# A change to a kernel

A Trainium2 kernel in Tile for eight cores. Each change is traced through the code before it is run; then its result is given, and at the end why.

## The inputs

From the reference program:

~~~python
D_MODEL = 2048
BATCH = 1
SEQ = 256
DEPTH = 1
N_MEM = 256
MLSTM_WIDTH = D_MODEL // 2
MLSTM_HEADS = 4
MLSTM_HEAD_DIM = MLSTM_WIDTH // MLSTM_HEADS
MLSTM_CHUNK = 64
CONV_WIDTH = 4
ATTN_WIDTH = D_MODEL - MLSTM_WIDTH
ATTN_HEAD_DIM = 128
ATTN_HEADS = ATTN_WIDTH // ATTN_HEAD_DIM
DILATED_PATTERNS = ((128, 1), (512, 4), (2048, 16))
ATTN_BLOCK = 128
REL_BUCKETS = 32
REL_MAX_DISTANCE = 2048
XATTN_HEADS = 4
XATTN_HEAD_DIM = D_MODEL // XATTN_HEADS
FFN_HIDDEN = -(-8 * D_MODEL // (3 * 256)) * 256
DEEPNORM_ALPHA = (2 * DEPTH) ** 0.25
DEEPNORM_BETA = (8 * DEPTH) ** -0.25
LN_EPS = 1e-5
IN_SPLITS = (MLSTM_WIDTH, MLSTM_WIDTH, MLSTM_WIDTH, MLSTM_WIDTH, MLSTM_HEADS, MLSTM_HEADS,
             ATTN_WIDTH, ATTN_WIDTH, ATTN_WIDTH)
IN_WIDTH = sum(IN_SPLITS)
kernel_name = "hymba_mlstm_dilated_attn_deepnorm"
_drawn_inputs = setup_float32
def setup_float32(seed: int = 0) -> dict:
    key = jax.random.key(0)
    ks = jax.random.split(key, 24)
    nrm = lambda k, shape, scale: jax.random.normal(k, shape, jnp.float32) * scale
    beta = DEEPNORM_BETA
    col_scales = (1.0, 1.0, beta, 1.0, 1.0, 1.0, 1.0, 1.0, beta)
    col_scale = jnp.concatenate([jnp.full((n,), s, jnp.float32) for n, s in zip(IN_SPLITS, col_scales)])
    x = nrm(ks[0], (BATCH, SEQ, D_MODEL), 1.0)
    mem = nrm(ks[1], (BATCH, N_MEM, D_MODEL), 1.0)
    w_in = nrm(ks[2], (DEPTH, D_MODEL, IN_WIDTH), D_MODEL ** -0.5) * col_scale
    forget_init = jnp.tile(jnp.linspace(3.0, 6.0, MLSTM_HEADS, dtype=jnp.float32)[None], (DEPTH, 1))
    gate_b = jnp.concatenate([nrm(ks[3], (DEPTH, MLSTM_HEADS), 0.1),
                              forget_init + nrm(ks[4], (DEPTH, MLSTM_HEADS), 0.1)], axis=-1)
    conv_w = nrm(ks[5], (DEPTH, CONV_WIDTH, 2 * MLSTM_WIDTH), CONV_WIDTH ** -0.5)
    conv_b = nrm(ks[6], (DEPTH, 2 * MLSTM_WIDTH), 0.02)
    mh_g = 1.0 + nrm(ks[7], (DEPTH, MLSTM_WIDTH), 0.02)
    rel_bias = nrm(ks[8], (REL_BUCKETS, ATTN_HEADS), 0.5)
    w_out = nrm(ks[9], (DEPTH, D_MODEL, D_MODEL), D_MODEL ** -0.5) * beta
    xq = nrm(ks[10], (DEPTH, D_MODEL, D_MODEL), D_MODEL ** -0.5)
    xk = nrm(ks[11], (DEPTH, D_MODEL, D_MODEL), D_MODEL ** -0.5)
    xv = nrm(ks[12], (DEPTH, D_MODEL, D_MODEL), D_MODEL ** -0.5) * beta
    xo = nrm(ks[13], (DEPTH, D_MODEL, D_MODEL), D_MODEL ** -0.5) * beta
    w1 = nrm(ks[14], (DEPTH, D_MODEL, FFN_HIDDEN), D_MODEL ** -0.5)
    w3 = nrm(ks[15], (DEPTH, D_MODEL, FFN_HIDDEN), D_MODEL ** -0.5)
    w2 = nrm(ks[16], (DEPTH, FFN_HIDDEN, D_MODEL), FFN_HIDDEN ** -0.5) * beta
    ln_g = 1.0 + nrm(ks[17], (DEPTH, 3, D_MODEL), 0.02)
    ln_b = nrm(ks[18], (DEPTH, 3, D_MODEL), 0.02)
    return {"x": x, "mem": mem, "w_in": w_in, "gate_b": gate_b, "conv_w": conv_w, "conv_b": conv_b,
            "mh_g": mh_g, "rel_bias": rel_bias, "w_out": w_out, "xq": xq, "xk": xk, "xv": xv,
            "xo": xo, "w1": w1, "w3": w3, "w2": w2, "ln_g": ln_g, "ln_b": ln_b}
def setup_float32(seed=0):
    import zlib
    import numpy as np
    out = dict(_drawn_inputs(seed))
    spreads = {}
    factors = {'conv_b': 8.0, 'mh_g': 8.0, 'rel_bias': 3.089}
    for name, (base, spread) in spreads.items():
        noise = np.random.default_rng([zlib.crc32(name.encode()), seed]).standard_normal(out[name].shape)
        drawn = base * np.exp(spread * noise) if base else spread * noise
        out[name] = __import__('jax').numpy.asarray(drawn.astype(out[name].dtype))
    for name, factor in factors.items():
        out[name] = (out[name] * factor).astype(out[name].dtype)
    return out
def setup_inputs():
    return {k: jnp.asarray(v).astype(jnp.bfloat16) for k, v in setup_float32(0).items()}
~~~

## The kernel

This version passes the check below. Parts that the changes do not touch are left out, as marked.

~~~python
import math
import numpy as np
import ml_dtypes
from concourse import bass, mybir
from concourse.libnrt import PhysicalAddress, get_dma_mask_from_physical, logical_to_physical_core_id
BF = mybir.dt.bfloat16
F32 = mybir.dt.float32
ALU = mybir.AluOpType
ACT = mybir.ActivationFunctionType
AX = mybir.AxisListType
ALPHA = 2.0 ** 0.25
EPS = 1e-5
GROUPS = [list(range(8))]
ALL8 = ("core_a", "core_b", "hbm")
def input_shard_spec():
    return {
        "rel_bias": (None, ALL8),
        "w_out": (None, None, ALL8),
        "xk": (None, None, ALL8),
        "xv": (None, None, ALL8),
        "xo": (None, None, ALL8),
        "w1": (None, None, ALL8),
        "w3": (None, None, ALL8),
        "w2": (None, ALL8, None),
    }
def _buckets():
    d = np.arange(256)
    f = np.maximum(d, 1).astype(np.float32)
    lb = 16 + (np.log(f / np.float32(16)) / np.float32(math.log(128.0)) * np.float32(16)).astype(np.int32)
    return np.where(d < 16, d, np.minimum(lb, 31))
def _tables():
    bk = _buckets()
    onehot = np.zeros((32, 384), np.float32)
# ... lines 34 to 43 left out
    maskln = np.where(cnt > 0, np.log(np.maximum(cnt, 1.0)), -30000.0).astype(np.float32)
    uu = np.arange(384)[None, :]
    tri = (p <= uu - 128).astype(np.float32)
    ident = np.eye(128, dtype=np.float32)
    anti = ident[::-1].copy()
    hi = maskln.astype(ml_dtypes.bfloat16)
    lo = (maskln - hi.astype(np.float32)).astype(ml_dtypes.bfloat16)
    bfc = np.concatenate([ident, anti, tri], axis=1).astype(ml_dtypes.bfloat16)
    return np.concatenate([hi, lo], axis=1), bfc, onehot.astype(ml_dtypes.bfloat16)
def kernel(tc, ins, outs):
    nc = tc.nc
    out = outs[0]
    pid = nc.partition_id()
    hd = pid // 2
    jj = pid % 2
    mask_np, bfc_np, onehot_np = _tables()
    mask_d = nc.inline_tensor(mask_np, name="c_mask")
    bfc_d = nc.inline_tensor(bfc_np, name="c_bf")
    onehot_d = nc.inline_tensor(onehot_np, name="c_onehot")
    wrow_d = nc.dram_tensor("wrow_scratch", [1, 384], BF)
    from contextlib import ExitStack
    with ExitStack() as es:
        sb = es.enter_context(tc.sbuf_pool(name="sb", bufs=1))
        big = es.enter_context(tc.sbuf_pool(name="big", bufs=1))
        wk = es.enter_context(tc.sbuf_pool(name="wk", bufs=2))
        pacc = es.enter_context(tc.psum_pool(name="pacc", bufs=3))
        ptp = es.enter_context(tc.psum_pool(name="ptp", bufs=2))
        pst = es.enter_context(tc.psum_pool(name="pst", bufs=2))
        pkv = es.enter_context(tc.psum_pool(name="pkv", bufs=1))
        def kvs(shape, dt=F32):
            return pkv.tile(shape, dt, name="kv", tag="kv")
        def acc(shape, dt=F32):
            return pacc.tile(shape, dt, name="acc", tag="acc")
        def tps(shape, dt=BF):
            return ptp.tile(shape, dt, name="tp", tag="tp")
        def sps(shape, dt=F32):
            return pst.tile(shape, dt, name="st", tag="st")
        kP = sb.tile([128, 2, 2, 256], BF, name="kP")
        vP = sb.tile([128, 2, 2, 256], BF, name="vP")
        bufP = [sb.tile([128, 2048], BF, name=f"bufP{H}") for H in range(2)]
        bufQ = [sb.tile([128, 2048], BF, name=f"bufQ{H}") for H in range(2)]
        bufF = sb.tile([128, 4096], BF, name="bufF")
        stB = [sb.tile([8, 256], F32, name=f"stB{H}") for H in range(2)]
        rG = sb.tile([128, 4], F32, name="rG")
        yAll = [b[:].rearrange("p (r f) -> p r f", r=8) for b in bufP]
        x1All = [b[:].rearrange("p (r k t) -> p r k t", r=8, k=2) for b in bufP]
        x2All = x1All
        oAll = [b[:].rearrange("p (r d t) -> p r d t", r=8, d=4) for b in bufQ]
        a2a = [b[:].rearrange("p (r f) -> p r f", r=8) for b in bufQ]
        fin = [bufF[:, H * 2048:(H + 1) * 2048].rearrange("p (r f) -> p r f", r=8) for H in range(2)]
        rM = bufF[:, 0:2316]
        shared = [t[:] for t in (kP, vP, bufF, rG, *bufP, *bufQ, *stB)]
        names = ["m0", "m1", "m2", "m3", "m4", "k", "v"]
        names += [f"{n}{H}" for n in ("y", "s0", "x1", "o", "s1", "x2", "a", "f") for H in range(2)]
        cc = es.enter_context(tc.collective(replica_groups=GROUPS, shared_outs=shared, sems=len(names)))
        sem_of = dict(zip(names, cc.sems))
        def gather(key, dst, src, pattern):
            inc = cc.remote_dma_broadcast_einops(dst, src, remote_sem=sem_of[key], repeat=pattern)
            cc.wait_inc(sem_of[key], inc, acquire=[dst])
        def pair_send(key, moves, acquire, to_self=False):
            sem = sem_of[key]
            incs = set()
            for arm in tc.SwitchCoreId([mybir.EngineType.Pool], n=128):
                rank = arm.logical % 8
                inc = 0
                for to in (rank ^ 1, rank) if to_self else (rank ^ 1,):
                    phys = logical_to_physical_core_id(arm.logical - rank + to, arm.node_id_4)
                    pa = PhysicalAddress.from_phys(phys, node_id=arm.node_id_4)
                    mask = get_dma_mask_from_physical(int(arm) % 128, phys)
                    for dst, src in moves(rank % 2):
                        cc.remote_dma(dst, src, remote_sem=sem, pid=pa.pnc, routing_id=pa.rid, dma_engine_mask=mask)
                        inc += bin(mask).count("1")
                incs.add(inc)
            (inc,) = incs
            cc.wait_inc(sem, inc, acquire=acquire)
        x_d = ins["x"][0]
        mem_d = ins["mem"][0]
        wi = ins["w_in"][0]
        bfc = sb.tile([128, 640], BF, name="bfc")
        nc.scalar.dma_start(out=bfc[:], in_=bfc_d[:, :])
        ident = bfc[:, 0:128]
        anti = bfc[:, 128:256]
        trib = bfc[:, 384:512]
        xr = big.tile([128, 2, 1024], BF, name="xr", offset=28800)
        for H in range(2):
            nc.sync.dma_start(out=xr[:, H, :], in_=x_d[H * 128:(H + 1) * 128, bass.ds(jj * 1024, 1024)])
        flight = []
        def load(out, in_):
            inst = nc.sync.dma_start(out=out, in_=in_)
            inst = getattr(inst, "ins", inst)
            if len(flight) >= 4:
                tc.add_manual_dep(
                    inst, flight[-4].name, mybir.DependencyInfo(mybir.DependencyClass.Sync, mybir.DependencyReason.DATA), reason="paced loads"
                )
            flight.append(inst)
        def wload(name, src, cols, n, **kw):
            chunks = src.shape[0] // 128
            t = big.tile([128, chunks, cols], BF, name=name, **kw)
            v = src.rearrange("(c p) f -> p c f", p=128)
            for i in range(n):
                sl = slice(i * chunks // n, (i + 1) * chunks // n)
                load(t[:, sl, :], v[:, sl, :])
            return t
        def half(name, col, cols, n, **kw):
            return wload(name, wi[bass.ds(jj * 1024, 1024), col if isinstance(col, slice) else bass.ds(col, cols)], cols, n, **kw)
        wkm = half("wkm", hd * 256 + 1024, 256, 2, offset=0)
        wg = half("wg", slice(4096, 4104), 8, 1, offset=28672)
        wqm = half("wqm", hd * 256, 256, 2, offset=4096)
        rows = sb.tile([15, 256], BF, name="rows")
        cw, cb = ins["conv_w"][0], ins["conv_b"]
        nc.scalar.dma_start(out=rows[0:4, :], in_=cw[:, bass.ds(hd * 256, 256)])
        nc.scalar.dma_start(out=rows[4:5, :], in_=cb[:, bass.ds(hd * 256, 256)])
        nc.scalar.dma_start(out=rows[5:9, :], in_=cw[:, bass.ds(hd * 256 + 1024, 256)])
        nc.scalar.dma_start(out=rows[9:10, :], in_=cb[:, bass.ds(hd * 256 + 1024, 256)])
        nc.scalar.dma_start(out=rows[10:11, :], in_=ins["mh_g"][:, bass.ds(hd * 256, 256)])
        nc.scalar.dma_start(out=rows[11:13, :], in_=ins["ln_g"][0, 0:2, bass.ds(pid * 256, 256)])
        nc.scalar.dma_start(out=rows[13:15, :], in_=ins["ln_b"][0, 0:2, bass.ds(pid * 256, 256)])
        onehot = sb.tile([32, 384], BF, name="onehot")
        nc.gpsimd.dma_start(out=onehot[:], in_=onehot_d[:, :])
        relb = sb.tile([32, 1], BF, name="relb")
        nc.gpsimd.dma_start(out=relb[:], in_=ins["rel_bias"][:, :])
        gb = sb.tile([1, 8], BF, name="gb")
        nc.scalar.dma_start(out=gb[:], in_=ins["gate_b"][:, :])
        mask = sb.tile([128, 2, 256], BF, name="mask")
        nc.gpsimd.dma_start(out=mask[:], in_=mask_d.rearrange("p (a f) -> p a f", a=2))
# ... lines 169 to 173 left out
        memr = big.tile([128, 2, 2048], BF, name="memr", offset=41216)
        memv = mem_d.rearrange("(b p) f -> p b f", p=128)
        for b in range(2):
            for q in range(2):
                load(memr[:, b, q * 1024:(q + 1) * 1024], memv[:, b, q * 1024:(q + 1) * 1024])
        wxk = wload("wxk", ins["xk"][0], 256, 4, offset=57600)
        wxv = wload("wxv", ins["xv"][0], 256, 4, offset=65792)
        xo_r = sb.tile([128, 2, 256], BF, name="xo_r")
        nc.sync.dma_start(out=xo_r[:], in_=x_d[:, bass.ds(pid * 256, 256)].rearrange("(b p) f -> p b f", p=128))
        rows2 = sb.tile([32, 128], BF, name="rows2")
        nc.sync.dma_start(out=rows2[0:16, :], in_=ins["ln_g"][0, 2, :].rearrange("(c p) -> c p", p=128))
        nc.sync.dma_start(out=rows2[16:32, :], in_=ins["ln_b"][0, 2, :].rearrange("(c p) -> c p", p=128))
        wout = wload("wout", ins["w_out"][0], 256, 4, offset=73984)
        wxq = wload("wxq", ins["xq"][0][:, bass.ds(hd * 512, 512)], 512, 8, offset=82176)
        wxo = wload("wxo", ins["xo"][0], 256, 4, offset=98560)
        ones_bf = sb.tile([128, 128], BF, name="ones_bf")
        nc.vector.memset(ones_bf[:], 1.0)
        ones_w = sb.tile([128, 256], BF, name="ones_w")
        nc.vector.memset(ones_w[:], 1.0)
        half_bf = sb.tile([1, 128], BF, name="half_bf")
        nc.vector.memset(half_bf[:], 0.5)
        inv_bf = sb.tile([128, 128], BF, name="inv_bf")
        nc.vector.memset(inv_bf[:], 1.0 / 2048.0)
        ones_f = sb.tile([128, 128], F32, name="ones_f")
        nc.vector.memset(ones_f[:], 1.0)
        inv_f = sb.tile([8, 128], F32, name="inv_f")
        nc.vector.memset(inv_f[:], 1.0 / 2048.0)
        Tf = sb.tile([128, 512], F32, name="Tf")
        nc.vector.tensor_copy(Tf[:, 0:384], bfc[:, 256:640])
        nc.vector.tensor_copy(Tf[:, 384:512], ident)
        T = Tf[:, 0:384]
        identf = Tf[:, 384:512]
        I32 = mybir.dt.int32
        def rstd(pool, dst, var):
            shp = list(var.shape)
            t = pool.tile(shp, F32, name="rs_t")
            nc.vector.tensor_scalar(dst.bitcast(I32), var.bitcast(I32), -0.5, float(0x5F3759DF), op0=ALU.mult, op1=ALU.add)
            for _ in range(2):
                nc.vector.tensor_tensor(t[:], dst, dst, op=ALU.mult)
                nc.vector.scalar_tensor_tensor(t[:], t[:], -0.5, var, op0=ALU.mult, op1=ALU.mult)
                nc.vector.scalar_tensor_tensor(dst, t[:], 1.5, dst, op0=ALU.add, op1=ALU.mult)
        mxs = es.enter_context(ExitStack())
        mx_ = mxs.enter_context(tc.sbuf_pool(name="mx", bufs=1))
        mw = mxs.enter_context(tc.sbuf_pool(name="mw", bufs=2))
        warm = mx_.tile([128, 512], BF, name="warm")
        nc.vector.memset(warm[:], 0.0)
        wps = kvs([128, 512])
        for i in range(9):
            nc.tensor.matmul(wps[:], warm[:, 0:128], warm[:], start=(i == 0), stop=(i == 8))
        xT = big.tile([128, 8, 2, 132], BF, name="xT", offset=32896)
        nc.vector.memset(xT[:, :, 0, 0:4], 0.0)
        for H in range(2):
            tp = tps([128, 8, 128])
            for i in range(8):
                nc.tensor.transpose(tp[:, i, :], xr[:, H, i * 128:(i + 1) * 128], ident)
            if H == 0:
                nc.vector.tensor_copy(xT[:, :, H, 4:132], tp[:])
# ... lines 231 to 233 left out
        xW = big.tile([128, 2, 8, 2, 64], BF, name="xW", offset=37120)
# ... lines 235 to 237 left out
        cols = sb.tile([128, 2, 15], F32, name="cols")
        tp = tps([128, 2, 16])
# ... lines 240 to 242 left out
        dg = mx_.tile([128, 2, 2, 5, 128], BF, name="dg")
# ... lines 244 to 247 left out
        mhg = mx_.tile([128, 2], F32, name="mhg")
        nc.vector.tensor_scalar(mhg[:], cols[:, :, 10], 0.5, None, op0=ALU.mult)
        Town = mx_.tile([128, 2, 2, 64], F32, name="Town")
# ... lines 251 to 255 left out
        wr = sb.tile([1, 384], BF, name="wr")
        nc.vector.tensor_copy(wr[:], wr_ps[:])
        nc.gpsimd.dma_start(out=wrow_d[:, :], in_=wr[:])
        btr = sb.tile([128, 256], BF, name="btr")
        toep = bass.AP(tensor=wrow_d, offset=0, ap=[[1, 128], [1, 256]])
        nc.gpsimd.dma_start(out=btr[:], in_=toep)
        sM = mx_.tile([128, 2316], BF, name="sM")
        own = mx_.tile([128, 1292], BF, name="own")
        LK, LQ, LA, LV, LVM, LO, LEND = 0, 512, 780, 1292, 1548, 2060, 2316
        OQ, OA, OV, OO = 0, 268, 780, 1036
        ps = acc([128, 2, 2, 128])
# ... lines 267 to 277 left out
        sG = mx_.tile([128, 4], F32, name="sG")
# ... lines 279 to 302 left out
        ps = acc([128, 2, 2, 128])
# ... lines 304 to 312 left out
        ps = acc([128, 2, 256])
# ... lines 314 to 318 left out
        ps = acc([128, 2, 256])
# ... lines 320 to 324 left out
        ysend = mx_.tile([128, 2, 256], BF, name="ysend")
        g = mx_.tile([128, 2, 2], F32, name="g")
        nc.vector.tensor_tensor(g[:].rearrange("p a b -> p (a b)"), sG[:], rG[:], op=ALU.add)
        ab = mx_.tile([128, 2], F32, name="ab")
# ... lines 329 to 331 left out
        nlf = mx_.tile([128, 2], F32, name="nlf")
# ... lines 333 to 340 left out
        Mb = mx_.tile([128, 256], F32, name="Mb")
        nc.vector.tensor_tensor_scan(Mb[:], cps[:], warm[:, 0:256], 0.0, op0=ALU.max, op1=ALU.max)
        negM = mx_.tile([128, 2, 64], F32, name="negM")
# ... lines 344 to 354 left out
        acol = mx_.tile([128, 2], F32, name="acol")
        nc.vector.tensor_tensor(acol[:], aps[:, 0:2], g[:, :, 0], op=ALU.add)
        em = mx_.tile([128, 1], F32, name="em")
        nc.scalar.activation(em[:], aps[:, 2:3], ACT.Exp)
        D = mx_.tile([128, 192], F32, name="D")
# ... lines 360 to 365 left out
        kmT = mx_.tile([128, 2, 256], BF, name="kmT")
        qmT = mx_.tile([128, 2, 2, 64], BF, name="qmT")
# ... lines 368 to 376 left out
        th = mx_.tile([128, 2, 256], BF, name="th_k")
# ... lines 378 to 386 left out
        thq = mx_.tile([128, 2, 2, 64], BF, name="th_q")
# ... lines 388 to 390 left out
        sw = mx_.tile([128, 2, 128], BF, name="sw")
# ... lines 392 to 399 left out
        qkT = mx_.tile([128, 2, 256], BF, name="qkT")
        nc.vector.tensor_tensor(qkT[:].rearrange("p a b -> p (a b)"), own[:, OA:OV], rM[:, LA:LV], op=ALU.add)
        qaT, kaT = qkT[:, 0], qkT[:, 1]
        for H in range(2):
# ... lines 404 to 410 left out
            mx = mw.tile([128, 1], F32, name="att_mx")
            nc.vector.tensor_reduce(mx[:], s[:, 0:n], axis=AX.X, op=ALU.max, negate=True)
            pr = mw.tile([128, 256], BF, name="att_p")
            sm = mw.tile([128, 1], F32, name="att_sm")
            nc.scalar.activation(pr[:, 0:n], s[:, 0:n], ACT.Exp, bias=mx[:], accum_out=sm[:])
            rc = mw.tile([128, 1], F32, name="att_rc")
# ... lines 417 to 421 left out
            pT = mw.tile([128, 2, 128], BF, name="att_pT")
# ... lines 423 to 433 left out
        tho = mx_.tile([128, 256], BF, name="tho")
# ... lines 435 to 442 left out
        dn = mx_.tile([128, 4], F32, name="dn")
# ... lines 444 to 446 left out
        bst = mx_.tile([128, 6], F32, name="bst")
        nc.vector.bn_stats(bst[:], nps[:, 0:256])
        mv = mx_.tile([128, 2], F32, name="mv")
# ... lines 450 to 452 left out
        hn = mx_.tile([128, 256], BF, name="hn")
        nc.vector.tensor_scalar(hn[:], nps[:, 0:256], mv[:, 0:1], dn[:, 3:4], op0=ALU.subtract, op1=ALU.mult)
        ym = mx_.tile([128, 256], BF, name="ym")
        nc.vector.scalar_tensor_tensor(ym[:], tho[:], 1.0, hn[:], op0=ALU.add, op1=ALU.mult)
        tp = tps([128, 2, 2, 64])
        for e in range(2):
            nc.tensor.transpose(tp[:, e, :, :].rearrange("p a b -> p (a b)"), ym[:, e * 128:(e + 1) * 128], ident)
        for e in range(2):
            nc.vector.tensor_scalar(ysend[:, :, 128 + e * 64:192 + e * 64], tp[:, e, :, :], mhg[:, e:e + 1], None, op0=ALU.mult)
        for H in range(2):
            gather(f"y{H}", yAll[H], ysend[:, H, :], "R p f -> S p R f")
        mxs.close()
        lt = es.enter_context(tc.sbuf_pool(name="lt", bufs=2, reuse_waits="tile"))
        memT = big.tile([128, 16, 256], BF, name="memT", offset=49408)
        for b in range(2):
            for gq in range(2):
                tp = kvs([128, 8, 128], BF)
                for i in range(8):
                    c = gq * 8 + i
                    nc.tensor.transpose(tp[:, i, :], memr[:, b, c * 128:(c + 1) * 128], ident)
                dst = memT[:, gq * 8:gq * 8 + 8, b * 128:(b + 1) * 128]
                if gq == 0:
                    nc.scalar.copy(dst, tp[:])
                else:
                    nc.vector.tensor_copy(dst, tp[:])
        ksend = sb.tile([128, 2, 256], BF, name="ksend")
        for d in range(2):
            ps = kvs([128, 256])
            for c in range(16):
                nc.tensor.matmul(ps[:], wxk[:, c, d * 128:(d + 1) * 128], memT[:, c, :], start=(c == 0), stop=(c == 15))
            nc.scalar.copy(ksend[:, d, :], ps[:])
        pair_send("k", lambda j: [(kP[:, j], ksend[:])], [kP[:]], to_self=True)
        vsend = sb.tile([128, 2, 256], BF, name="vsend")
        for b in range(2):
            ps = kvs([128, 256])
            for c in range(16):
                nc.tensor.matmul(ps[:], memT[:, c, b * 128:(b + 1) * 128], wxv[:, c, :], start=(c == 0), stop=(c == 15))
            nc.scalar.copy(vsend[:, b, :], ps[:])
        pair_send("v", lambda j: [(vP[:, j], vsend[:])], [vP[:]], to_self=True)
        xres = sb.tile([128, 2, 2, 128], BF, name="xres")
        tp = tps([128, 2, 2, 128])
        for k in range(2):
            for H in range(2):
                nc.tensor.transpose(tp[:, k, H, :], xo_r[:, H, k * 128:(k + 1) * 128], ident)
        nc.vector.tensor_copy(xres[:], tp[:])
        cols2 = sb.tile([128, 32], F32, name="cols2")
        tp = tps([128, 32])
        nc.tensor.transpose(tp[:], rows2[:], ident[0:32, 0:32])
        nc.vector.tensor_copy(cols2[:], tp[:])
        w1 = wload("w1t", ins["w1"][0], 704, 16, offset=0)
        w3 = wload("w3t", ins["w3"][0], 704, 16, offset=22528)
        w2 = big.tile([128, 6, 2048], BF, name="w2t", offset=45056)
        nc.vector.memset(w2[64:128, 5, :], 0.0)
        for i in range(5):
            for q in range(2):
                sl = slice(q * 1024, (q + 1) * 1024)
                load(w2[:, i, sl], ins["w2"][0][i * 128:(i + 1) * 128, sl])
        load(w2[0:64, 5, :], ins["w2"][0][640:704, :])
        def norm_stats(l, H, resid, ps):
            xp = wk.tile([128, 2, 2, 128], BF, name="xp")
            nc.vector.scalar_tensor_tensor(xp[:, 0], resid, ALPHA, ps[:], op0=ALU.mult, op1=ALU.add)
            nc.scalar.activation(xp[:, 1], xp[:, 0], ACT.Square)
            sp_ = sps([1, 2, 128])
            for k in range(2):
                nc.tensor.matmul(sp_[:], ones_bf[:, 0:1], xp[:, :, k, :], start=(k == 0), stop=(k == 1))
            st = wk.tile([1, 256], F32, name="st_send")
            nc.vector.tensor_copy(st[:], sp_[:].rearrange("p a b -> p (a b)"))
            gather(f"s{l}{H}", stB[H][:], st[:], "R p f -> S (R p) f")
            return xp
        def norm_apply(l, H, xp):
            mp = kvs([128, 2, 128])
            nc.tensor.matmul(mp[:], inv_f[:], stB[H][:], start=True, stop=True)
            ms = wk.tile([128, 2, 128], F32, name="ms")
            nc.vector.tensor_copy(ms[:], mp[:])
            var = wk.tile([128, 128], F32, name="var")
            nc.vector.tensor_tensor(var[:], ms[:, 0, :], ms[:, 0, :], op=ALU.mult)
            nc.vector.tensor_tensor(var[:], ms[:, 1, :], var[:], op=ALU.subtract)
            nc.vector.tensor_scalar(var[:], var[:], 0.0, EPS, op0=ALU.max, op1=ALU.add)
            rs = wk.tile([128, 128], F32, name="rs")
            rstd(wk, rs[:], var[:])
            t = wk.tile([128, 2, 128], F32, name="xn")
            nc.vector.tensor_tensor(t[:], xp[:, 0], ms[:, 0:1, :].broadcast_to([128, 2, 128]), op=ALU.subtract)
            nc.vector.tensor_tensor(t[:], t[:], rs[:].unsqueeze(1).broadcast_to([128, 2, 128]), op=ALU.mult)
            xs = sb.tile([128, 2, 128], BF, name=f"xs{l}{H}")
            for k in range(2):
                nc.vector.tensor_scalar(xs[:, k, :], t[:, k, :], cols[:, k, 11 + l:12 + l], cols[:, k, 13 + l:14 + l], op0=ALU.mult, op1=ALU.add)
            gather(f"x{l + 1}{H}", x1All[H], xs[:], "R p a f -> S p R a f")
            return xs
        def stage_wout(H):
            ps = acc([128, 2, 128])
            y = yAll[H]
            for k in range(2):
                i = 0
                for r in range(8):
                    nc.tensor.matmul(ps[:, k, :], wout[:, 8 + r, k * 128:(k + 1) * 128], y[:, r, 0:128], start=(i == 0), stop=False)
                    i += 1
                for h in range(4):
                    for e in range(2):
                        nc.tensor.matmul(
                            ps[:, k, :], wout[:, h * 2 + e, k * 128:(k + 1) * 128],
                            y[:, 2 * h:2 * h + 2, 128 + e * 64:192 + e * 64], start=False, stop=(i == 15),
                        )
                        i += 1
            return norm_stats(0, H, xres[:, :, H, :], ps)
        def stage_xattn(H):
            x1 = x1All[H]
            qp = acc([128, 4, 64])
            for d in range(4):
                for c in range(16):
                    nc.tensor.matmul(
                        qp[:, d, :], wxq[:, c, d * 128:(d + 1) * 128], x1[:, c // 2, c % 2, bass.ds(jj * 64, 64)],
                        start=(c == 0), stop=(c == 15),
                    )
            qT = lt.tile([128, 4, 64], BF, name="xqT")
            nc.scalar.activation(qT[:], qp[:], ACT.Copy, scale=512.0 ** -0.5)
            sp_ = acc([64, 256])
            for d in range(4):
                nc.tensor.matmul(sp_[:], qT[:, d, :], kP[:, d // 2, d % 2, :], start=(d == 0), stop=(d == 3))
            mx = lt.tile([64, 1], F32, name="x_mx")
            nc.vector.tensor_reduce(mx[:], sp_[:], axis=AX.X, op=ALU.max, negate=True)
            pr = lt.tile([64, 256], BF, name="x_p")
            sm = lt.tile([64, 1], F32, name="x_sm")
            nc.scalar.activation(pr[:], sp_[:], ACT.Exp, bias=mx[:], accum_out=sm[:])
            rc = lt.tile([64, 1], F32, name="x_rc")
            nc.vector.reciprocal(rc[:], sm[:])
            nc.vector.tensor_scalar(pr[:], pr[:], rc[:], None, op0=ALU.mult)
            tp = tps([128, 2, 64])
            for b in range(2):
                nc.tensor.transpose(tp[:, b, :], pr[:, b * 128:(b + 1) * 128], ident[0:64, 0:64])
            pT = lt.tile([128, 2, 64], BF, name="x_pT")
            nc.vector.tensor_copy(pT[:], tp[:])
            op_ = acc([128, 4, 64])
            for d in range(4):
                for b in range(2):
                    nc.tensor.matmul(
                        op_[:, d, :], vP[:, d // 2, b, (d % 2) * 128:(d % 2) * 128 + 128],
                        pT[:, b, :], start=(b == 0), stop=(b == 1),
                    )
            os_ = lt.tile([128, 4, 64], BF, name="osend")
            nc.scalar.copy(os_[:], op_[:])
            gather(f"o{H}", oAll[H], os_[:], "R p a f -> S p R a f")
        def stage_xo(H, x1s):
            o = oAll[H]
            ps = acc([128, 2, 128])
            for k in range(2):
                i = 0
                for h in range(4):
                    for d in range(4):
                        nc.tensor.matmul(
                            ps[:, k, :], wxo[:, h * 4 + d, k * 128:(k + 1) * 128], o[:, 2 * h:2 * h + 2, d, :],
                            start=(i == 0), stop=(i == 15),
                        )
                        i += 1
            return norm_stats(1, H, x1s[:], ps)
        def stage_ffn(H):
            x2 = x2All[H]
            hT = lt.tile([128, 6, 128], BF, name="hT")
            nc.vector.memset(hT[64:128, 5, :], 0.0)
            for t0 in (0, 2, 4):
                ps = acc([128, 2, 2, 128])
                for t in (t0, t0 + 1):
                    for wi_, w in ((0, w1), (1, w3)):
                        m = 128 if t < 5 else 64
                        for c in range(16):
                            nc.tensor.matmul(
                                ps[0:m, wi_, t - t0, :], w[:, c, t * 128:t * 128 + m], x2[:, c // 2, c % 2, :],
                                start=(c == 0), stop=(c == 15),
                            )
                parts = [(128, slice(0, 2))] if t0 < 4 else [(128, slice(0, 1)), (64, slice(1, 2))]
                for m, sl in parts:
                    nn = sl.stop - sl.start
                    th = lt.tile([128, 2, 128], BF, name="f_th")
                    nc.scalar.activation(th[0:m, 0:nn], ps[0:m, 0, sl, :], ACT.Tanh, scale=0.5)
                    gg = lt.tile([128, 2, 128], F32, name="f_g")
                    nc.vector.scalar_tensor_tensor(gg[0:m, 0:nn], th[0:m, 0:nn], 1.0, ps[0:m, 0, sl, :], op0=ALU.add, op1=ALU.mult)
                    nc.vector.scalar_tensor_tensor(
                        hT[0:m, t0 + sl.start:t0 + sl.stop, :], gg[0:m, 0:nn], 0.5, ps[0:m, 1, sl, :], op0=ALU.mult, op1=ALU.mult
                    )
            part = lt.tile([128, 8, 16, 16], BF, name="part")
            for q in range(4):
                ps = acc([128, 4, 128])
                for t in range(4):
                    for kc in range(6):
                        nc.tensor.matmul(
                            ps[:, t, :], w2[:, kc, (q * 4 + t) * 128:(q * 4 + t + 1) * 128], hT[:, kc, :],
                            start=(kc == 0), stop=(kc == 5),
                        )
                dst = part[:, :, q * 4:(q + 1) * 4, :].rearrange("p s c t -> p c s t")
                src = ps[:].rearrange("p c (s t) -> p c s t", s=8)
                if q % 2 == 0:
                    nc.vector.tensor_copy(dst, src)
                else:
                    nc.scalar.copy(dst, src)
            s = sem_of[f"a{H}"]
            inc = cc.remote_dma_broadcast_einops(
                a2a[H], part[:].rearrange("p s c t -> p s (c t)"), remote_sem=s, rearrange="R p S f -> S p R f"
            )
            cc.wait_inc(s, inc, acquire=[a2a[H]])
        def stage_out(H):
            ps = kvs([128, 256])
            for r in range(8):
                nc.tensor.matmul(ps[:], ident, a2a[H][:, r, :], start=(r == 0), stop=(r == 7))
            z = lt.tile([128, 2, 16, 16], BF, name="z")
            x2v = x2All[H].rearrange("p r k t -> p (r k) t")[:, :, bass.ds(pid * 16, 16)]
            nc.vector.scalar_tensor_tensor(z[:, 0], x2v, ALPHA, ps[:].rearrange("p (c t) -> p c t", c=16), op0=ALU.mult, op1=ALU.add)
            nc.scalar.activation(z[:, 1], z[:, 0], ACT.Square)
            sp_ = sps([128, 512])
            nc.tensor.matmul(sp_[:], inv_bf[:], z[:].rearrange("p a c t -> p (a c t)"), start=True, stop=True)
            ms = lt.tile([128, 2, 16], F32, name="z_ms")
            nc.vector.tensor_reduce(ms[:], sp_[:].rearrange("p (a c t) -> p a t c", a=2, c=16), axis=AX.X, op=ALU.add)
            var = lt.tile([128, 16], F32, name="z_var")
            nc.vector.tensor_tensor(var[:], ms[:, 0, :], ms[:, 0, :], op=ALU.mult)
            nc.vector.tensor_tensor(var[:], ms[:, 1, :], var[:], op=ALU.subtract)
            nc.vector.tensor_scalar(var[:], var[:], 0.0, EPS, op0=ALU.max, op1=ALU.add)
            rs = lt.tile([128, 16], F32, name="z_rs")
            rstd(lt, rs[:], var[:])
            t = lt.tile([128, 16, 16], F32, name="z_t")
            nc.vector.tensor_tensor(t[:], z[:, 0], ms[:, 0:1, :].broadcast_to([128, 16, 16]), op=ALU.subtract)
            nc.vector.tensor_tensor(t[:], t[:], rs[:].unsqueeze(1).broadcast_to([128, 16, 16]), op=ALU.mult)
            nc.vector.tensor_tensor(t[:], t[:], cols2[:, 0:16].unsqueeze(2).broadcast_to([128, 16, 16]), op=ALU.mult)
            zo_ = lt.tile([128, 2, 16, 8], BF, name="z_o")
            nc.vector.tensor_tensor(
                zo_[:].rearrange("p i t k -> p k i t"),
                t[:].rearrange("p (k i) t -> p k i t", i=2),
                cols2[:, 16:32].rearrange("p (k i) -> p k i", i=2).unsqueeze(3).broadcast_to([128, 8, 2, 16]), op=ALU.add
            )
            tp = tps([128, 2, 128])
            for i in range(2):
                nc.tensor.transpose(tp[:, i, :], zo_[:, i].rearrange("p t k -> p (t k)"), ident)
            fs = lt.tile([128, 256], BF, name="fs")
            nc.scalar.copy(fs[:], tp[:].rearrange("p a b -> p (a b)"))
            gather(f"f{H}", fin[H], fs[:], "R p f -> S p R f")
            dst = out[0, H * 128:(H + 1) * 128, :].flatten().rearrange("(s p f) -> p s f", s=8, f=256)
            nc.sync.dma_start(out=dst, in_=fin[H])
        xp = [stage_wout(H) for H in range(2)]
        x1s = [norm_apply(0, H, xp[H]) for H in range(2)]
        for H in range(2):
            stage_xattn(H)
        xp = [stage_xo(H, x1s[H]) for H in range(2)]
        for H in range(2):
            norm_apply(1, H, xp[H])
        stage_ffn(0)
        stage_out(0)
        stage_ffn(1)
        stage_out(1)
~~~

## The check

Each version is built for the chip and then run in the instruction-level simulator with its race detector on. The run must end, and the outputs must be finite and agree with the reference within bounds. A version can fail by a data race, a semaphore race, a deadlock, NaN or inf, wrong values, a read of memory that it has not written, or a refusal by the build. The simulator fills memory that was never written with NaN and refuses most reads of bytes that still belong to an earlier tile. Tile gives a tile its slot at its first write; tiles of one tag take their slots in the order in which the code first writes them, while other ready work may be reordered; a deadlock over slots is found when the kernel is built.

## Change 1, to the kernel above

~~~diff
--- before.py
+++ after.py
@@ -180,9 +180,9 @@
         wxv = wload("wxv", ins["xv"][0], 256, 4, offset=65792)
         xo_r = sb.tile([128, 2, 256], BF, name="xo_r")
         nc.sync.dma_start(out=xo_r[:], in_=x_d[:, bass.ds(pid * 256, 256)].rearrange("(b p) f -> p b f", p=128))
-        rows2 = sb.tile([32, 128], BF, name="rows2")
-        nc.sync.dma_start(out=rows2[0:16, :], in_=ins["ln_g"][0, 2, :].rearrange("(c p) -> c p", p=128))
-        nc.sync.dma_start(out=rows2[16:32, :], in_=ins["ln_b"][0, 2, :].rearrange("(c p) -> c p", p=128))
+        rows2 = sb.tile([96, 128], BF, name="rows2")
+        for i, n in enumerate(("ln_g", "ln_b")):
+            nc.sync.dma_start(out=rows2[i * 48:(i + 1) * 48, :], in_=ins[n][0].rearrange("l (c p) -> (l c) p", p=128))
         wout = wload("wout", ins["w_out"][0], 256, 4, offset=73984)
         wxq = wload("wxq", ins["xq"][0][:, bass.ds(hd * 512, 512)], 512, 8, offset=82176)
         wxo = wload("wxo", ins["xo"][0], 256, 4, offset=98560)
@@ -495,19 +495,38 @@
             for H in range(2):
                 nc.tensor.transpose(tp[:, k, H, :], xo_r[:, H, k * 128:(k + 1) * 128], ident)
         nc.vector.tensor_copy(xres[:], tp[:])
-        cols2 = sb.tile([128, 32], F32, name="cols2")
-        tp = tps([128, 32])
-        nc.tensor.transpose(tp[:], rows2[:], ident[0:32, 0:32])
-        nc.vector.tensor_copy(cols2[:], tp[:])
+        cols2 = sb.tile([128, 2, 3, 16], F32, name="cols2")
+        gb1 = sb.tile([128, 2, 16], BF, name="gb1")
+        tp = tps([128, 96])
+        nc.tensor.transpose(tp[:], rows2[:], ident[0:96, 0:96])
+        nc.vector.tensor_copy(cols2[:].rearrange("p i l c -> p (i l c)"), tp[:])
+        nc.vector.tensor_copy(gb1[:], cols2[:, :, 0, :])
+        agx = sb.tile([128, 2, 2, 128], F32, name="agx")
+        for k in range(2):
+            nc.vector.tensor_scalar(agx[:, k], xres[:, k], cols[:, k, 11:12], ALPHA, op0=ALU.mult, op1=ALU.mult)
+        gwp = kvs([128, 4, 2])
+        for d in range(4):
+            for c in range(16):
+                nc.tensor.matmul(gwp[:, d], wxq[:, c, d * 128:(d + 1) * 128], gb1[:, :, c], start=(c == 0), stop=(c == 15))
+        gwq = sb.tile([128, 4, 2], BF, name="gwq")
+        nc.scalar.copy(gwq[:], gwp[:])
+        gkp = kvs([128, 2, 256])
+        for i in range(2):
+            for d in range(4):
+                nc.tensor.matmul(
+                    gkp[:, i], gwq[:, d, i:i + 1].broadcast_to([128, 128]), kP[:, d // 2, d % 2, :], start=(d == 0), stop=(d == 3)
+                )
+        gk = sb.tile([128, 2, 256], F32, name="gk")
+        nc.scalar.activation(gk[:], gkp[:], ACT.Copy, scale=512.0 ** -0.5)
         w1 = wload("w1t", ins["w1"][0], 704, 16, offset=0)
         w3 = wload("w3t", ins["w3"][0], 704, 16, offset=22528)
         w2 = big.tile([128, 6, 2048], BF, name="w2t", offset=45056)
-        nc.vector.memset(w2[64:128, 5, :], 0.0)
         for i in range(5):
             for q in range(2):
                 sl = slice(q * 1024, (q + 1) * 1024)
                 load(w2[:, i, sl], ins["w2"][0][i * 128:(i + 1) * 128, sl])
-        load(w2[0:64, 5, :], ins["w2"][0][640:704, :])
+        for q in range(2):
+            load(w2[:, 5, q * 1024:(q + 1) * 1024], ins["w2"][0][576:704, q * 1024:(q + 1) * 1024])
         def norm_stats(l, H, resid, ps):
             xp = wk.tile([128, 2, 2, 128], BF, name="xp")
             nc.vector.scalar_tensor_tensor(xp[:, 0], resid, ALPHA, ps[:], op0=ALU.mult, op1=ALU.add)
@@ -519,24 +538,51 @@
             nc.vector.tensor_copy(st[:], sp_[:].rearrange("p a b -> p (a b)"))
             gather(f"s{l}{H}", stB[H][:], st[:], "R p f -> S (R p) f")
             return xp
-        def norm_apply(l, H, xp):
+        def norm_apply(H, xp):
             mp = kvs([128, 2, 128])
             nc.tensor.matmul(mp[:], inv_f[:], stB[H][:], start=True, stop=True)
-            ms = wk.tile([128, 2, 128], F32, name="ms")
-            nc.vector.tensor_copy(ms[:], mp[:])
             var = wk.tile([128, 128], F32, name="var")
-            nc.vector.tensor_tensor(var[:], ms[:, 0, :], ms[:, 0, :], op=ALU.mult)
-            nc.vector.tensor_tensor(var[:], ms[:, 1, :], var[:], op=ALU.subtract)
+            nc.scalar.activation(var[:], mp[:, 0, :], ACT.Square)
+            t = wk.tile([128, 2, 128], F32, name="xn")
+            nc.vector.tensor_tensor(t[:], xp[:, 0], mp[:, 0:1, :].broadcast_to([128, 2, 128]), op=ALU.subtract)
+            nc.vector.tensor_tensor(var[:], mp[:, 1, :], var[:], op=ALU.subtract)
             nc.vector.tensor_scalar(var[:], var[:], 0.0, EPS, op0=ALU.max, op1=ALU.add)
+            nc.vector.reciprocal(var[:], var[:])
             rs = wk.tile([128, 128], F32, name="rs")
-            rstd(wk, rs[:], var[:])
-            t = wk.tile([128, 2, 128], F32, name="xn")
-            nc.vector.tensor_tensor(t[:], xp[:, 0], ms[:, 0:1, :].broadcast_to([128, 2, 128]), op=ALU.subtract)
+            nc.scalar.activation(rs[:], var[:], ACT.Sqrt)
             nc.vector.tensor_tensor(t[:], t[:], rs[:].unsqueeze(1).broadcast_to([128, 2, 128]), op=ALU.mult)
-            xs = sb.tile([128, 2, 128], BF, name=f"xs{l}{H}")
+            xs = sb.tile([128, 2, 128], BF, name=f"xs1{H}")
             for k in range(2):
-                nc.vector.tensor_scalar(xs[:, k, :], t[:, k, :], cols[:, k, 11 + l:12 + l], cols[:, k, 13 + l:14 + l], op0=ALU.mult, op1=ALU.add)
-            gather(f"x{l + 1}{H}", x1All[H], xs[:], "R p a f -> S p R a f")
+                nc.vector.tensor_scalar(xs[:, k, :], t[:, k, :], cols[:, k, 12:13], cols[:, k, 14:15], op0=ALU.mult, op1=ALU.add)
+            gather(f"x2{H}", x2All[H], xs[:], "R p a f -> S p R a f")
+        def row_stats(H):
+            mine = lt.tile([8, 2, 2, 64], F32, name="st_own")
+            sv = stB[H][:].rearrange("p (i t) -> p i t", i=2)[:, :, bass.ds(jj * 64, 64)]
+            nc.vector.tensor_copy(mine[:], sv.unsqueeze(2).broadcast_to([8, 2, 2, 64]))
+            cst = kvs([128, 2, 2])
+            for i in range(2):
+                nc.tensor.matmul(cst[:, i, 0:1], stB[H][:, i * 128:i * 128 + 128], inv_f[:, 0:1], start=True, stop=True)
+                nc.tensor.matmul(cst[:, i, 1:2], mine[:, i].rearrange("p a b -> p (a b)"), inv_f[:, 0:1], start=True, stop=True)
+            cs = lt.tile([128, 2, 2], F32, name="cs")
+            nc.vector.tensor_scalar(cs[:, 0], cst[:, 0], -1.0, None, op0=ALU.mult)
+            var = lt.tile([128, 2], F32, name="cvar")
+            nc.vector.tensor_tensor(var[:], cs[:, 0], cs[:, 0], op=ALU.mult)
+            nc.vector.tensor_tensor(var[:], cst[:, 1], var[:], op=ALU.subtract)
+            nc.vector.tensor_scalar(var[:], var[:], 0.0, EPS, op0=ALU.max, op1=ALU.add)
+            rstd(lt, cs[:, 1], var[:])
+            return cs
+        def local_norm(H, xp, cs):
+            dd = lt.tile([128, 2, 128], F32, name="dd")
+            nc.vector.tensor_scalar(dd[:, 0], identf, cs[:, 1, 0:1], None, op0=ALU.mult)
+            nc.vector.tensor_scalar(dd[:, 1], dd[:, 0], cs[:, 0, 0:1], None, op0=ALU.mult)
+            mp = kvs([128, 2, 128])
+            nc.tensor.matmul(mp[:], ones_f[:], dd[:], start=True, stop=True)
+            t = lt.tile([128, 2, 128], F32, name="xn1")
+            nc.vector.tensor_tensor(t[:], xp[:, 0], mp[:, 0:1, :].broadcast_to([128, 2, 128]), op=ALU.mult)
+            nc.vector.tensor_tensor(t[:], t[:], mp[:, 1:2, :].broadcast_to([128, 2, 128]), op=ALU.add)
+            xs = sb.tile([128, 2, 128], BF, name=f"xs0{H}")
+            for k in range(2):
+                nc.scalar.activation(xs[:, k, :], t[:, k, :], ACT.Identity, scale=cols[:, k, 11:12], bias=cols[:, k, 13:14])
             return xs
         def stage_wout(H):
             ps = acc([128, 2, 128])
@@ -553,8 +599,12 @@
                             y[:, 2 * h:2 * h + 2, 128 + e * 64:192 + e * 64], start=False, stop=(i == 15),
                         )
                         i += 1
+            xg = wk.tile([128, 2, 128], BF, name="xg")
+            for k in range(2):
+                nc.vector.scalar_tensor_tensor(xg[:, k], ps[:, k], cols[:, k, 11:12], agx[:, k, H], op0=ALU.mult, op1=ALU.add)
+            gather(f"x1{H}", x1All[H], xg[:], "R p a f -> S p R a f")
             return norm_stats(0, H, xres[:, :, H, :], ps)
-        def stage_xattn(H):
+        def stage_xattn(H, cs_of):
             x1 = x1All[H]
             qp = acc([128, 4, 64])
             for d in range(4):
@@ -568,11 +618,15 @@
             sp_ = acc([64, 256])
             for d in range(4):
                 nc.tensor.matmul(sp_[:], qT[:, d, :], kP[:, d // 2, d % 2, :], start=(d == 0), stop=(d == 3))
+            cs = cs_of(H)
+            s_ = lt.tile([64, 256], F32, name="x_s")
+            nc.vector.scalar_tensor_tensor(s_[:], gk[0:64, 0, :], cs[0:64, 0, 1:2], sp_[:], op0=ALU.mult, op1=ALU.add)
+            nc.vector.scalar_tensor_tensor(s_[:], s_[:], cs[0:64, 1, 1:2], gk[0:64, 1, :], op0=ALU.mult, op1=ALU.add)
             mx = lt.tile([64, 1], F32, name="x_mx")
-            nc.vector.tensor_reduce(mx[:], sp_[:], axis=AX.X, op=ALU.max, negate=True)
+            nc.vector.tensor_reduce(mx[:], s_[:], axis=AX.X, op=ALU.max, negate=True)
             pr = lt.tile([64, 256], BF, name="x_p")
             sm = lt.tile([64, 1], F32, name="x_sm")
-            nc.scalar.activation(pr[:], sp_[:], ACT.Exp, bias=mx[:], accum_out=sm[:])
+            nc.scalar.activation(pr[:], s_[:], ACT.Exp, bias=mx[:], accum_out=sm[:])
             rc = lt.tile([64, 1], F32, name="x_rc")
             nc.vector.reciprocal(rc[:], sm[:])
             nc.vector.tensor_scalar(pr[:], pr[:], rc[:], None, op0=ALU.mult)
@@ -607,27 +661,22 @@
         def stage_ffn(H):
             x2 = x2All[H]
             hT = lt.tile([128, 6, 128], BF, name="hT")
-            nc.vector.memset(hT[64:128, 5, :], 0.0)
             for t0 in (0, 2, 4):
                 ps = acc([128, 2, 2, 128])
                 for t in (t0, t0 + 1):
+                    lo = min(t * 128, 576)
                     for wi_, w in ((0, w1), (1, w3)):
-                        m = 128 if t < 5 else 64
                         for c in range(16):
                             nc.tensor.matmul(
-                                ps[0:m, wi_, t - t0, :], w[:, c, t * 128:t * 128 + m], x2[:, c // 2, c % 2, :],
+                                ps[:, wi_, t - t0, :], w[:, c, lo:lo + 128], x2[:, c // 2, c % 2, :],
                                 start=(c == 0), stop=(c == 15),
                             )
-                parts = [(128, slice(0, 2))] if t0 < 4 else [(128, slice(0, 1)), (64, slice(1, 2))]
-                for m, sl in parts:
-                    nn = sl.stop - sl.start
-                    th = lt.tile([128, 2, 128], BF, name="f_th")
-                    nc.scalar.activation(th[0:m, 0:nn], ps[0:m, 0, sl, :], ACT.Tanh, scale=0.5)
-                    gg = lt.tile([128, 2, 128], F32, name="f_g")
-                    nc.vector.scalar_tensor_tensor(gg[0:m, 0:nn], th[0:m, 0:nn], 1.0, ps[0:m, 0, sl, :], op0=ALU.add, op1=ALU.mult)
-                    nc.vector.scalar_tensor_tensor(
-                        hT[0:m, t0 + sl.start:t0 + sl.stop, :], gg[0:m, 0:nn], 0.5, ps[0:m, 1, sl, :], op0=ALU.mult, op1=ALU.mult
-                    )
+                th = lt.tile([128, 2, 128], BF, name="f_th")
+                nc.scalar.activation(th[:], ps[:, 0], ACT.Tanh, scale=0.5)
+                gg = lt.tile([128, 2, 128], F32, name="f_g")
+                nc.vector.scalar_tensor_tensor(gg[:], th[:], 1.0, ps[:, 0], op0=ALU.add, op1=ALU.mult)
+                nc.vector.scalar_tensor_tensor(hT[:, t0:t0 + 2, :], gg[:], 0.5, ps[:, 1], op0=ALU.mult, op1=ALU.mult)
+            nc.vector.memset(hT[0:64, 5, :], 0.0)
             part = lt.tile([128, 8, 16, 16], BF, name="part")
             for q in range(4):
                 ps = acc([128, 4, 128])
@@ -669,12 +718,12 @@
             t = lt.tile([128, 16, 16], F32, name="z_t")
             nc.vector.tensor_tensor(t[:], z[:, 0], ms[:, 0:1, :].broadcast_to([128, 16, 16]), op=ALU.subtract)
             nc.vector.tensor_tensor(t[:], t[:], rs[:].unsqueeze(1).broadcast_to([128, 16, 16]), op=ALU.mult)
-            nc.vector.tensor_tensor(t[:], t[:], cols2[:, 0:16].unsqueeze(2).broadcast_to([128, 16, 16]), op=ALU.mult)
+            nc.vector.tensor_tensor(t[:], t[:], cols2[:, 0, 2, :].unsqueeze(2).broadcast_to([128, 16, 16]), op=ALU.mult)
             zo_ = lt.tile([128, 2, 16, 8], BF, name="z_o")
             nc.vector.tensor_tensor(
                 zo_[:].rearrange("p i t k -> p k i t"),
                 t[:].rearrange("p (k i) t -> p k i t", i=2),
-                cols2[:, 16:32].rearrange("p (k i) -> p k i", i=2).unsqueeze(3).broadcast_to([128, 8, 2, 16]), op=ALU.add
+                cols2[:, 1, 2, :].rearrange("p (k i) -> p k i", i=2).unsqueeze(3).broadcast_to([128, 8, 2, 16]), op=ALU.add
             )
             tp = tps([128, 2, 128])
             for i in range(2):
@@ -685,12 +734,16 @@
             dst = out[0, H * 128:(H + 1) * 128, :].flatten().rearrange("(s p f) -> p s f", s=8, f=256)
             nc.sync.dma_start(out=dst, in_=fin[H])
         xp = [stage_wout(H) for H in range(2)]
-        x1s = [norm_apply(0, H, xp[H]) for H in range(2)]
+        css = {}
+        def cs_of(H):
+            css[H] = row_stats(H)
+            return css[H]
         for H in range(2):
-            stage_xattn(H)
+            stage_xattn(H, cs_of)
+        x1s = [local_norm(H, xp[H], css[H]) for H in range(2)]
         xp = [stage_xo(H, x1s[H]) for H in range(2)]
         for H in range(2):
-            norm_apply(1, H, xp[H])
+            norm_apply(H, xp[H])
         stage_ffn(0)
         stage_out(0)
         stage_ffn(1)
~~~

### Trace

1. Hunks in order.
 a. `rows2` grows from [32,128] to [96,128], filled by two loads of 48 rows.
 b. `cols2` becomes [128,2,3,16]. New names: `gb1`, `agx`, `gwp`/`gkp` (tag kv), `gwq`, `gk`. The `w2` memset goes, and chunk 5 is loaded from rows 576:704.
 c. `norm_apply` loses its layer index, `ms` and `rstd`. `row_stats` and `local_norm` are new.
 d. `stage_wout` makes `xg` and sends it on sem `x1{H}` into `x1All[H]`, which is bufP.
 e. `stage_xattn` corrects its scores in `s_`.
 f. `stage_ffn` uses `lo` and always 128 rows; the memset of `hT[0:64, 5, :]` comes last.
 g. `stage_out` reindexes `cols2`.
 h. In the driver, `local_norm` replaces the first `norm_apply`.

2. Hunk a. `rearrange("l (c p) -> (l c) p", p=128)` on [3,2048] gives 48 rows at stride 128. i=0 fills rows 0:48 and i=1 fills rows 48:96, so all 96 are written before the transpose. Row 48i+16l+c lands at `cols2[:, i, l, c]`. The final norm reads `cols2[:, 0, 2, :]` and `cols2[:, 1, 2, :]`, the gain and bias of layer 2, as before. `ident[0:96, 0:96]` matches the 96 input partitions.

3. Precomputation. `gb1` holds gain and bias of layer 0; column c stands for model columns c*128+p, the same order as `wxq[:, c]`. `gwp[:, d]` runs 16 matmuls for each of d=0..3. Each start clears bits in the bank, but the d groups run one after another and are finished when the next starts, so no sum is lost. `gkp` uses a stationary operand of step 0 broadcast to 128 columns; the Trainium skill gives a fast-load column step range of -1,023 to 1,024, which contains 0. Its output is 2×256×4 = 2048 bytes, exactly one bank. `kP` is received by the earlier `pair_send("k", ...)`, whose body is printed and whose wait acquires `kP[:]`. Does the single kv slot close a cycle? `gwp` is released by the copy into `gwq`, and `gkp` by the activation into `gk`. Neither waits on later work, so no cycle forms.

4. Algebra of the delayed norm. `agx[:, k]` = xres·g·ALPHA and `xg` = ps·g + agx, so xg = g·(ALPHA·x + ps). The true x1 is rstd·(xg − mean·g) + b. Scores are therefore rstd·(q(xg)·k − mean·gk0) + gk1. The code does `gk[0:64, 0, :]` times `cs[0:64, 0, 1:2]` (minus the mean) plus `sp_`, then times `cs[0:64, 1, 1:2]` plus `gk[0:64, 1, :]`. Both `qT` and `gk` carry 512^-0.5. Values agree. Each instruction has at most one PSUM tensor input.

5. `row_stats`. `stB[H]` is [8,256]: 128 sums, then 128 square sums. `sv` is [8,2,64] at jj*64; `unsqueeze(2)` and the broadcast give [8,2,2,64], equal to `mine`. `cst[:, 0]` holds the mean for all rows and for own rows, `cst[:, 1]` the second moments. Own rows are duplicated over 128 partitions and 0:64 is read, matching `sp_` of 64 rows. `cs` has two lt slots and two live values until `local_norm`, so both survive.

6. `local_norm` and `norm_apply`. `dd[:, 0]` = diag(rstd) and `dd[:, 1]` = diag(−mean·rstd); ones times it broadcasts both over partitions. Then t = xp·rstd − mean·rstd, scaled by column 11 and biased by column 13. `norm_apply` uses columns 12 and 14, the layer 1 entries. Every vector operation there takes one PSUM operand, `mp`. The old xp slots in wk (bufs=2) are last read in `local_norm`, before `stage_xo` writes the next xp pair.

7. FFN. For t=5, `lo = min(640, 576)` = 576, so the tile covers hidden rows 576..703. Rows 576..639 repeat t=4; they sit in `hT[0:64, 5]` and are zeroed after the multiply writes them. Partitions 64:128 pair with w2 rows 640..703. `w2[:, 5]` is loaded in full, so the removed memset leaves no unwritten bytes. t=0 and t=2 have lo 0 and 256, unchanged.

8. Space: sb gains about 5 KiB (`agx` 2 KiB, `gk` 2 KiB, the rest small), and lt gains about 8 KiB while wk loses `ms` and `rs_t` and gains `xg`. The exact total cannot be formed from the shortened listing; with big ending at 98560+8192 = 106752 bytes, the visible pools are short of the usable space.

9. The moved send. `yAll` and `x1All` are both views of `bufP`: region r of each is 256 columns at r*256. Old order on core A: wout, then `gather(f"s{l}{H}", ...)`, then `norm_apply` reading `stB[H]`, which needs statistics from all eight cores. Core B sends its statistics only after its own wout matmuls have read all of `y[:, r, ...]`. So the arrival of s0 proved that every peer had finished with bufP[H], and only then did A send x1. That was the release for reuse.

10. New order: `gather(f"x1{H}", x1All[H], xg[:], ...)` stands before `norm_stats` and depends only on A's local `ps`. Can A write into B while B still reads y? Take H=0. A has all eight y slices and finishes its 32 matmuls. B may have received a slice later, or its PE may still be in the k=0 loop or behind the `gwp`/`gkp` matmuls queued before wout. A's broadcast writes region A of B's bufP[0], which B reads as `y[:, A, 0:128]` and again for k=1. No printed semaphore goes from B's reads to A's send: y says that data arrived at A, not that B consumed it.

11. Could the wait close it? `cc.wait_inc(sem_of[key], inc, acquire=[dst])` acts on the receiver: it orders B's later reads of x1 after the arrivals. Nothing in the call makes A wait for B. A ready signal issued per send is not visible in the code; `shared_outs=shared` is given once, at opening. The Trainium skill does not say that a remote write waits for the readers of its destination.

12. Other reuses. s1 over s0 in `stB`: s1 needs o from all, and each o follows `s_`, hence the stB reads. x2 over x1 needs s1 from all, which follows each core's x1 reads. a over o in bufQ needs x2 from all, after s1 and hence after the o reads. These keep their causal chain; only y to x1 has lost it.

13. Weighing. Arithmetic, shapes and slots hold. The one fault found is the x1 broadcast over bufP while peers may still read y. It is unordered on every schedule as printed, though a hidden readiness handshake in the collective would remove it. A race detector would name the pair before any wrong value reaches the output. The forecast is a data race on `bufP`.

Verdict before the run: it fails with a data race (chance of passing: 27 in 100).

### Result

The version failed with a data race.

~~~text
concourse.bass_interp.WorkerRaceCondition: Worker process crashed during simulation: 1 (exit code 1), 2 (exit code 1), 3 (exit code 1), 4 (exit code 1), 5 (exit code 1), 6 (exit code 1), 7 (exit code 1), 8 (exit code 1)
Worker 1 raised bass_rust.RaceCondition: Multi-core race on bufP0_124: prior op issued by core 0, current op issued by core 7 (detected on core 0)
WRITE(bufP0_124) without proper synchronization with prior op READ(bufP0_124) which is core 0 PE instruction #902, but this WRITE is only synchronized with core 0 PE instructions through #650.
Prior Instruction I-2261 :  PE Matmult out=[dt.float32@acc_2237_set+128:[[256, 128], [1, 128]]] in=[dt.bfloat16@bufP0_124_set+1792:[[2048, 128], [1, 128]], dt.bfloat16@wout_199_set+3968:[[4096, 128], [1, 128]]] start_tensor_calc=False stop_tensor_calc=False tile_size=(128, 128) tile_position=(0, 0) ldweights=False  layer=timed_kernel
Current Instruction I-2273 :  PL RemoteDMABroadcastHostgenTriggerAnt wait:S[DVE_88]>=70 out=[dt.bfloat16@bufP0_124_set:[[2048, 128], [1, 2048]]] in=[dt.bfloat16@xg_2270_set:[[256, 128], [1, 256]]] contiguous_bytes=512 remote_sem=112 remote_sem_name=collective_11_88 local_sem_update=SyncUpdate(sync_type='semaphore', id=145, ant_name='DMAHOSTGEN1_88', update_mode='sem-add-imm', update_value=16, update_reg=None) src_stride_d=0 src_stride_i=262144 src_stride_j=0 dst_stride_s=512 dst_stride_i=262144 dst_stride_j=0 dim_i=128 dim_j=1 dst_shared=False cce=0 cce_dtype=0 replica_group_size=8 port_peer_o [cut]
Prior Instruction Traceback:
File "kernel.py", line 736, in kernel
xp = [stage_wout(H) for H in range(2)]
File "kernel.py", line 593, in stage_wout
nc.tensor.matmul(ps[:, k, :], wout[:, 8 + r, k * 128:(k + 1) * 128], y[:, r, 0:128], start=(i == 0), stop=False)
~~~

## Trying a fix

Steps 9 and 10 found this. Core 7's x1 broadcast I-2273 writes `bufP0_124`, while core 0's PE #902 (I-2261, k=1, r=7, offset 1792) reads `y`; synchronization reaches only #650. The early x1 needs an idle buffer: `bufQ`, with o moved to `bufP`.

~~~diff
--- before.py
+++ after.py
@@ -87,7 +87,7 @@
         rG = sb.tile([128, 4], F32, name="rG")
         yAll = [b[:].rearrange("p (r f) -> p r f", r=8) for b in bufP]
-        x1All = [b[:].rearrange("p (r k t) -> p r k t", r=8, k=2) for b in bufP]
-        x2All = x1All
-        oAll = [b[:].rearrange("p (r d t) -> p r d t", r=8, d=4) for b in bufQ]
+        x1All = [b[:].rearrange("p (r k t) -> p r k t", r=8, k=2) for b in bufQ]
+        x2All = [b[:].rearrange("p (r k t) -> p r k t", r=8, k=2) for b in bufP]
+        oAll = [b[:].rearrange("p (r d t) -> p r d t", r=8, d=4) for b in bufP]
         a2a = [b[:].rearrange("p (r f) -> p r f", r=8) for b in bufQ]
         fin = [bufF[:, H * 2048:(H + 1) * 2048].rearrange("p (r f) -> p r f", r=8) for H in range(2)]
~~~

x1 enters unused `bufQ`. Each core's o needs x1 from all, and each x1 follows its sender's y reads, so o may enter `bufP`. x2 follows s1 from all, hence the o reads; a follows x2 from all, hence the x1 reads. No space or semaphore is added. The remaining risk is a later race or a numerical fault of the delayed norm that the first race hid; the chains make a pass likely. Chance of passing: 87 in 100.

The patched version passed the check.

The run confirms that exchanging the buffers of x1 and o removes the race and bares no second fault under the check; the patched version was not run on a chip. The patch cures the fault: x2 and a keep their buffers, and no wait is added for the early send. It gives up nothing of the change. Sending x1 only after reading `stB` would also restore the order, but would give up the early send.

## Why change 1 failed

As called here, `cc.wait_inc` by itself executes nothing and holds no engine; `acquire=[dst]` orders the receiver's later accesses, so the wait for x1 on a receiver cannot delay the core that sends it. Before the change, x1 left at the end of `norm_apply`, which needed statistics from all eight cores.

On a chip harm is possible (not run): the Trainium skill calls unsynced concurrent access to the same memory a real hazard, and a lagging core would multiply x1 bytes as y.

The trace in hindsight. The forecast was right. Steps 9 and 10 decided it. The message settles the doubt in step 11 and the "hidden readiness handshake" of step 13: whatever ordering existed stopped short of the y read. In the patched version two reuses of step 12 change: x2 lands over o, and a lands over x1.

False: step 6, "Every vector operation there takes one PSUM operand": of the vector operations in `norm_apply` only the two subtractions read `mp`; the `tensor_scalar` calls, the reciprocal and the multiply by `rs` read none. Step 8, "about 5 KiB": `agx` 2048, `gk` 2048, `cols2` 256 more, `gb1` 64 and `gwq` 16 make 4432 bytes.

To carry over. When a remote send is moved ahead of an exchange with its receivers, check whether that exchange was what proved that they had finished with the destination bytes, under whatever view's name they used them.
